# A change to a kernel

A Trainium2 kernel in Tile. Each change is traced through the code before it is run; then its result is given, and at the end why.

## The inputs

From the reference program:

~~~python
D_MODEL = 1024
BATCH = 1
SEQ = 256
DEPTH = 2
CONV_DIM = 512
CONV_WIDTH = 3
RET_HEADS = 4
RET_HEAD_DIM = 128
RET_DIM = RET_HEADS * RET_HEAD_DIM
GLA_HEADS = 4
GLA_KEY_HEAD_DIM = 64
GLA_VAL_HEAD_DIM = 128
GLA_KEY_DIM = GLA_HEADS * GLA_KEY_HEAD_DIM
GLA_VAL_DIM = GLA_HEADS * GLA_VAL_HEAD_DIM
GLA_GATE_RANK = 16
GLA_GATE_TAU = 16.0
N_BRANCHES = 3
CHUNK = 64
D_FF = (((8 * D_MODEL + 2) // 3 + 255) // 256) * 256
ROPE_BASE = 10000.0
EPS = 1e-6
IN_COLS = 3 * CONV_DIM + 4 * RET_DIM + 2 * GLA_KEY_DIM + 2 * GLA_VAL_DIM + GLA_GATE_RANK + N_BRANCHES * D_MODEL
GRID_W = 64
CTX_LEN = 256
CONV_K = 31
MLSTM_HEADS = 4
MLSTM_DIM = 1024
MLSTM_HEAD_DIM = MLSTM_DIM // MLSTM_HEADS
MLSTM_CHUNK = 64
M_INIT = -1e30
ATTN_HEADS = 8
ATTN_KV_HEADS = 2
ATTN_GROUP = ATTN_HEADS // ATTN_KV_HEADS
ATTN_HEAD_DIM = 64
ATTN_DIM = ATTN_HEADS * ATTN_HEAD_DIM
KV_DIM = ATTN_KV_HEADS * ATTN_HEAD_DIM
Q_BLOCK = 128
ROPE_THETA = 10000.0
D_FF_2 = 2816
FFN_CONV_K = 3
N_BRANCH = 3
def setup_inputs(seed=0):
    out = dict(first_inputs(seed))
    for name, value in second_inputs(seed + 1).items():
        if name != "x":
            out[name + "_2"] = value
    return out
def setup_inputs(seed=0):
    import zlib
    import numpy as np
    out = dict(_drawn_inputs(seed))
    spreads = {}
    factors = {'ada_b_2': 4.141,
     'norm1_w_2': 8.0,
     'norm2_w_2': 8.0,
     'branch_gate_b_2': 8.0,
     'conv_dw_b_2': 8.0,
     'conv_ln_w_2': 8.0,
     'conv_ln_b_2': 8.0,
     'mlstm_norm_w_2': 8.0,
     'q_norm_w_2': 8.0,
     'k_norm_w_2': 8.0,
     'ffn_conv_b_2': 8.0}
    for name, (base, spread) in spreads.items():
        noise = np.random.default_rng([zlib.crc32(name.encode()), seed]).standard_normal(out[name].shape)
        drawn = base * np.exp(spread * noise) if base else spread * noise
        out[name] = jnp.asarray(drawn.astype(out[name].dtype))
    for name, factor in factors.items():
        out[name] = (out[name] * factor).astype(out[name].dtype)
    return out
~~~

## The kernel

This version passes the check below. Parts that the changes do not touch are left out, as marked.

~~~python
import math
from contextlib import ExitStack
import numpy as np
import concourse.bass as bass
from concourse import mybir
F32 = mybir.dt.float32
F32R = mybir.dt.float32r
I32 = mybir.dt.int32
U8 = mybir.dt.uint8
AF = mybir.ActivationFunctionType
ALU = mybir.AluOpType
AX = mybir.AxisListType
SEQ = 256
D = 1024
NK = 8
EPS = 1e-6
MAGIC = 12582912.0
# ... lines 18 to 24 stand in the diff
GQ, GK, GV, GR, GA, GT = 3584, 3840, 4096, 4608, 5120, 5136
X, C, BOTH = (0,), (1,), (0, 1)
def _bits(value, width, count):
    from fractions import Fraction
    parts, rest = [], Fraction(value)
    for _ in range(count):
        if rest == 0:
            parts.append(0.0)
            continue
        e = math.floor(math.log2(abs(float(rest))))
        q = Fraction(2) ** (e - width + 1)
        part = (abs(rest) // q) * q * (1 if rest > 0 else -1)
        parts.append(float(part))
        rest -= part
    return parts
def _two_pi():
    from fractions import Fraction
    return 2 * Fraction(31415926535897932384626433832795028841971693993751058209749445923, 10**64)
class Vectors:
    def __init__(self):
        self.at, self.cols, self.n = {}, [], 0
    def add(self, name, a):
        a = np.asarray(a)
        if a.ndim == 1:
            a = a.reshape(-1, 128)
        self.at[name] = (self.n, a.shape[0])
        self.n += a.shape[0]
        self.cols.append(a)
    def array(self):
        return np.ascontiguousarray(np.concatenate(self.cols, 0).T)
class Stream:
    def __init__(self, total):
        self.specs, self.at, self.off, self.total = [], {}, 0, total
    def add(self, *spec):
        if spec not in self.at:
            self.at[spec] = self.off
            self.specs.append(spec)
            self.off += 128 * spec[3] * spec[5]
            assert self.off <= self.total
        return self.at[spec]
    def array(self, inputs):
        assert self.off == self.total, (self.off, self.total)
        out = np.empty(self.total, np.float32)
        at = 0
        for name, l, r0, kt, c0, width in self.specs:
            n = 128 * kt * width
            w = inputs[name][l, r0 : r0 + 128 * kt]
            if isinstance(c0, tuple):
                w = np.concatenate([w[:, c : c + n_] for c, n_ in c0], 1)
            else:
                w = w[:, c0 : c0 + width]
            out[at : at + n].reshape(128, kt, width)[:] = w.reshape(kt, 128, width).transpose(1, 0, 2)
            at += n
        return out
class Kern:
    TEMPS = set(
        "acc sq xw r2 mn ab E ql kl on yt cu cy ang kk k1 x1 gm ga fc ft dp lns ct cg qn kd pT pr pre lf F m nA mh adr fc s1".split()
    )
# ... lines 83 to 89 stand in the diff
        self.taps = taps or {}
        self.parts = parts
# ... lines 92 to 98 stand in the diff
        self.ada_run = self.ada_steps()
        self.ada_done = self.ada_goal = 0
        self.beats = 0
    def nm(self, s):
        self.uid += 1
        return f"{s}{self.uid}"
    def u(self, name, dt=F32, n=512):
        if name in self.TEMPS:
            t = self.p_t.tile([128, 512], dt, tag="t", name=self.nm(name))
        else:
            t = self.p_u.tile([128, 512], dt, tag="u", name=self.nm(name))
        return t if n == 512 else t[:, 0:n]
    def uh(self, name, dt=F32):
        t = self.halves.pop((name, dt), None)
        if t is not None:
            return t[:, 256:512]
        t = self.halves[name, dt] = self.u(name, dt)
        return t[:, 0:256]
    def un(self, name, n, dt=F32):
        return self.u(name, dt) if n == 512 else self.uh(name, dt)
    def bu(self, name, dt=F32):
        return self.p_p.tile([128, 512], dt, tag="mp", name=self.nm(name))
    def hu(self, name, dt=F32R):
        return self.p_h.tile([128, 512], dt, tag="h", name=self.nm(name))
    def sm(self, name, n=16):
        return self.p_s.tile([128, 16], F32, tag="s", name=self.nm(name))[:, 0:n]
    def mm(self, name):
        return self.p_ps.tile([128, 512], F32, tag="mm", name=self.nm(name))
    def aux(self, name):
        return self.p_aux.tile([128, 512], F32, tag="aux", name=self.nm(name))
    def pv(self, name):
        return self.p_pv.tile([128, 512], F32, tag="pv", name=self.nm(name))
    def col(self, name, i=0):
        at, n = self.vec.at[name]
        return self.vecs[:, at + i : at + i + 1]
    def cols(self, name):
        at, n = self.vec.at[name]
        return self.vecs[:, at : at + n]
    def tap(self, name, ap):
        if name in self.taps:
            self.nc.sync.dma_start(self.taps[name], ap)
    def load(self, at, n, stream="stream"):
        if at == 0 and stream == "stream" and self.early is not None:
            raw, self.early = self.early, None
            return raw
        with self.tc.high_priority(offset=self.PRE_DMA):
            raw = self.p_w.tile([128, 1024], F32, tag="raw", name=self.nm("raw"), bufs=self.RAW)[:, 0:n]
            self.nc.sync.dma_start(raw, self.d[stream][at : at + 128 * n].rearrange("(p n) -> p n", p=128))
        return raw
    def halve(self, raw, n):
        nc = self.nc
        with self.tc.high_priority(offset=self.PRE_SPLIT):
# ... lines 151 to 159 stand in the diff
        raw = self.load(self.stream.add(name, l, r0, kt, c0, width), n)
        return [t.rearrange("p (k c) -> p k c", k=kt) for t in self.halve(raw, n)]
    def mmT(self, out, w, xh, xl, cs=slice(0, 128), first=True, last=True, mid=None):
        wh, wl = w
        kt = len(xh)
        mm = self.nc.tensor.matmul
        for k in range(kt):
            mm(out, wh[:, k, cs], xh[k], start=first and k == 0, stop=False)
        for k in range(kt):
            if mid and k == kt // 2:
                mid()
            mm(out, wl[:, k, cs], xh[k], start=False, stop=False)
        for k in range(kt):
            mm(out, wh[:, k, cs], xl[k], start=False, stop=last and k == kt - 1)
    def mmK(self, out, w, xh, xl, first=True, last=True):
        wh, wl = w
        kt = len(xh)
        mm = self.nc.tensor.matmul
        for k in range(kt):
            mm(out, xh[k], wh[:, k, :], start=first and k == 0, stop=False)
        for k in range(kt):
            mm(out, xh[k], wl[:, k, :], start=False, stop=False)
        for k in range(kt):
            mm(out, xl[k], wh[:, k, :], start=False, stop=last and k == kt - 1)
    def rsqrt(self, y, x, n):
        V = self.nc.vector
        t = self.sm("rst", n)
        V.tensor_scalar(y.bitcast(I32), x.bitcast(I32), 1, None, ALU.logical_shift_right)
        V.tensor_scalar(y.bitcast(I32), y.bitcast(I32), -1, 0x5F3759DF, ALU.mult, ALU.add)
        for _ in range(3):
            V.tensor_tensor(out=t, in0=y, in1=y, op=ALU.mult)
            V.scalar_tensor_tensor(t, t, -0.5, x, ALU.mult, ALU.mult)
            V.scalar_tensor_tensor(y, t, 1.5, y, ALU.add, ALU.mult)
# ... lines 193 to 210 left out
        V = nc.vector
        ps = self.aux("st")
        n = parts[0].shape[-1] // 128
        for i, p in enumerate(parts):
            for tt in range(n):
                nc.tensor.matmul(ps[:, 2 * tt : 2 * tt + 2], p[:, tt * 128 : (tt + 1) * 128], mean_ones, start=i + tt == 0, stop=i == len(parts) - 1 and tt == n - 1)
        return self.rs_diags(ps[:, 0 : 2 * n : 2])
    def rs_pair(self, x, scale):
        V = self.nc.vector
        n = x.shape[-1]
        h, y, t = self.sm("ms", n), self.sm("rs", n), self.sm("rst", n)
        V.tensor_scalar(h, x, -0.5 * scale, -0.5 * EPS, ALU.mult, ALU.add)
        V.tensor_scalar(y.bitcast(I32), h.bitcast(I32), -0.5, float(0x5F3759DF - 0x40000000 - 0x400000), ALU.mult, ALU.add)
        for _ in range(3):
            for tt in range(n):
                c = slice(tt, tt + 1)
                V.scalar_tensor_tensor(t[:, c], y[:, c], h[:, c], y[:, c], ALU.mult, ALU.mult)
            V.scalar_tensor_tensor(y, t, 1.5, y, ALU.add, ALU.mult)
        return y
    def rs_diags(self, x):
        self.rsy = y = self.rs_pair(x, 1.0)
        dg = [self.dgt() for _ in range(x.shape[-1])]
        for tt in range(len(dg)):
            self.nc.vector.tensor_scalar(dg[tt], self.ident, y[:, tt : tt + 1], None, ALU.mult)
        return dg
    def spread(self, dg):
        ps = self.aux("rsb")
        for t in range(len(dg)):
            self.nc.tensor.matmul(ps[:, t * 128 : (t + 1) * 128], self.ones, dg[t], start=True, stop=True)
        return ps[:, 0 : 128 * len(dg)]
    def setup(self, es):
        tc, nc, d = self.tc, self.nc, self.d
        MS = bass.MemoryType
        self.PRE_DMA, self.PRE_SPLIT, self.PRE_SOON, self.PRE_NORM = 600, 80, 150, 300
        self.p_c = es.enter_context(tc.tile_pool(name="pc", bufs=1))
# ... lines 246 to 252 stand in the diff
        self.p_k = pool("pk", 1)
        self.p_v = pool("pv", 5)
        self.p_kc = pool("pkc", 4)
        self.p_p = pool("pp", 4)
        self.p_z = pool("pz", 2)
        self.p_g2 = pool("pg2", 2)
        self.p_ps = es.enter_context(tc.tile_pool(name="pps", bufs=3, space=MS.PSUM))
        self.p_aux = es.enter_context(tc.tile_pool(name="paux", bufs=3, space=MS.PSUM))
        self.p_pv = es.enter_context(tc.tile_pool(name="ppv", bufs=2, space=MS.PSUM))
        c = self.p_c
        self.xc = c.tile([128, 8, 512], F32, name="xc")
        self.vecs = c.tile([128, self.vec.n], F32, name="vecs")
        self.c2 = c.tile([128, 16], F32, name="c2")
        with tc.high_priority(offset=5000):
            nc.sync.dma_start(self.vecs[:, 0:8], d["vecs"][:, 0:8])
            for j in range(4):
                nc.sync.dma_start(self.x_pair(j), d["xT"][256 * j : 256 * j + 256].rearrange("(k p) t -> p k t", p=128))
                if j == FIRST and "b1" in self.parts:
                    self.early = self.load(self.stream.add("w_in", 0, 0, 3, ((GV, 256), (GA, 16)), 272), 816)
        nc.scalar.dma_start(self.c2, d["c2"])
        nc.scalar.dma_start(self.vecs[:, 8:], d["vecs"][:, 8:])
        self.mats = c.tile([128, 128], F32, name="mats")
        nc.scalar.dma_start(self.mats, d["ident"])
        self.ident = self.mats
        self.one256 = c.tile([128, 256], F32, name="one256")
        nc.gpsimd.memset(self.one256, 1.0)
        self.ones = self.one256[:, 0:128]
        self.m1024 = c.tile([128, 2], F32, name="m1024")
        nc.gpsimd.memset(self.m1024, 1.0 / 1024)
        self.modc = c.tile([128, 8, 46], F32, name="modc")
        nc.gpsimd.memset(self.modc, 0.0)
        self.pick = c.tile([128, 16], F32, name="pick")
        nc.vector.tensor_reduce(self.pick, self.ident.rearrange("p (j r) -> p r j", j=4)[:, 0:16], AX.X, ALU.add)
# ... lines 286 to 290 left out
        nc.scalar.activation(th, c2, AF.Tanh, scale=0.5)
# ... lines 292 to 345 left out
    def b1_tables(self):
# ... lines 347 to 349 left out
        V = nc.vector
# ... lines 351 to 358 left out
        def rnd(dst, src, scale):
            V.tensor_scalar(dst, src, scale, MAGIC, ALU.mult, ALU.add)
            V.tensor_scalar(dst, dst, MAGIC, None, ALU.subtract)
# ... lines 362 to 364 left out
        A = _bits(big, 5, 9)
# ... lines 366 to 405 left out
    def b1_norm(self, wname):
        A, V = self.nc.scalar, self.nc.vector
        st = {}
        hl = [(self.u("xh", F32R), self.u("xl", F32R)) for _ in range(4)]
        with self.tc.high_priority(offset=self.PRE_NORM):
            for j, (hi, lo) in enumerate(hl):
                for a in range(2):
                    sl, k = slice(a * 256, a * 256 + 256), 2 * j + a
                    A.activation(hi[:, sl], self.xc[:, k, 0:256], AF.Copy, scale=self.col(wname, k))
        with self.soon():
            for j, (hi, lo) in enumerate(hl):
                for a in range(2):
                    sl, k = slice(a * 256, a * 256 + 256), 2 * j + a
                    V.scalar_tensor_tensor(lo[:, sl], self.xc[:, k, 0:256], self.col(wname, k), hi[:, sl].bitcast(F32), ALU.mult, ALU.subtract)
        self.later("norm", self.b1_norm_rest(wname, st))
        return (*self.pairs(hl), st)
    def b1_norm_rest(self, wname, st):
        A, V = self.nc.scalar, self.nc.vector
# ... lines 424 to 435 left out
                A.activation(t[:, a * 256 : a * 256 + 256], self.xc[:, 2 * j + a, 0:256], AF.Copy, scale=self.col(wname, 2 * j + a))
            xw.append(t)
        yield from self.until(now + self.T2)
        hl = [(self.hu("hh"), self.hu("hl")) for _ in range(4)]
        with self.tc.high_priority(offset=self.PRE_NORM):
            rs = self.spread(dg)
            st["rs"] = self.u("rsc", n=256)
            A.activation(st["rs"], rs, AF.Copy)
            for j in range(4):
                v3 = xw[j].rearrange("p (a t) -> p a t", a=2)
                V.tensor_tensor(out=v3, in0=rs[:, None, :].to_broadcast([128, 2, 256]), in1=v3, op=ALU.mult)
                A.activation(hl[j][0], xw[j], AF.Copy)
            for j in range(4):
                V.tensor_tensor(out=hl[j][1], in0=xw[j], in1=hl[j][0].bitcast(F32), op=ALU.subtract)
        st["HL"] = self.pairs(hl)
        yield
    def scaled(self, out, ps, st, by=1.0):
        rs = st["rs"][:, None, :].to_broadcast([128, 2, 256])
        v3 = lambda t: t.rearrange("p (a t) -> p a t", a=2)
        self.nc.vector.scalar_tensor_tensor(v3(out), v3(ps), by, rs, ALU.mult, ALU.mult)
    def b1_post(self, wname, proj):
        nc = self.nc
        A, V, G = nc.scalar, nc.vector, nc.gpsimd
        ms = []
        def pairs():
            for j in range(4):
                ps = proj(j)
                t = self.gu("mo")
                with self.tc.high_priority(offset=self.PRE_NORM):
                    yield ps.rearrange("p (a t) -> p a t", a=2)
                    for a in range(2):
                        A.activation(t[:, a * 256 : a * 256 + 256], ps[:, a * 256 : a * 256 + 256], AF.Copy, scale=self.col(wname, 2 * j + a))
                ms.append(t.rearrange("p (a t) -> p a t", a=2))
# ... lines 469 to 475 stand in the diff
        add = lambda e, j: e.tensor_tensor(out=self.x_pair(j), in0=ms[j], in1=self.x_pair(j), op=ALU.add)
        with self.tc.high_priority(offset=self.PRE_NORM):
            mult(0)
            mult(1)
            add(G, 1)
            add(V, 0)
            mult(2)
            add(G, 2)
            mult(3)
            add(V, 3)
    def hl(self, src, name, scale=None, new=None):
        nc = self.nc
        hi, lo = [(new or self.u)(name + x, F32R) for x in "hl"]
        if scale is None:
            nc.scalar.activation(hi, src, AF.Copy)
            nc.vector.tensor_tensor(out=lo, in0=src, in1=hi.bitcast(F32), op=ALU.subtract)
        else:
            nc.scalar.activation(hi, src, AF.Copy, scale=scale)
            nc.vector.scalar_tensor_tensor(lo, src, scale, hi.bitcast(F32), ALU.mult, ALU.subtract)
        return hi, lo
    def b1_pairT(self, l, c0, H, L, name="w_in"):
        ps = self.mm("pj")
        if name in ("w_out", "w_out_2"):
            ws = [self.chunk(name, l, 0, 8, c0 + a * 128, 128) for a in range(2)]
            for k in (slice(0, 6), slice(6, 8)):
                for a, (wh, wl) in enumerate(ws):
                    self.mmT(ps[:, a * 256 : a * 256 + 256], (wh[:, k], wl[:, k]), H[k], L[k], first=k.start + a == 0, last=k.stop + a == 9)
                self.tick()
            return ps
        for a in range(2):
            w = self.chunk(name, l, 0, 8, c0 + a * 128, 128)
            self.mmT(ps[:, a * 256 : a * 256 + 256], w, H, L)
            self.tick()
# ... lines 509 to 512 left out
        ps = self.mm("pk")
# ... lines 514 to 521 left out
        ps = [bank("pk"), bank("pk")]
# ... lines 523 to 530 left out
        ps = self.aux("ga")
# ... lines 532 to 535 left out
        ps = self.mm("dn")
# ... lines 537 to 543 left out
    def silu_gate(self, ps, name="sg"):
        nc = self.nc
        t = self.u(name)
        nc.scalar.activation(t, ps, AF.Tanh, scale=0.5)
        nc.vector.scalar_tensor_tensor(t, t, 1.0, ps, ALU.add, ALU.mult)
        return t
    def b1_layer(self, l, ahead):
        nc = self.nc
        V, A, G, T = nc.vector, nc.scalar, nc.gpsimd, nc.tensor
# ... lines 553 to 558 left out
        self.drain("norm")
        H, L = st["HL"]
# ... lines 561 to 587 left out
        self.drain("conv")
        for nm, c0 in (("q", RQ), ("k", RK)):
            for g in range(2):
# ... lines 591 to 593 left out
                bc = lambda t, lo=0, hi=128: t[lo:hi, None, :].to_broadcast([hi - lo, 2, 256])
                v = lambda t, lo=0, hi=128: t[lo:hi].rearrange("p (a t) -> p a t", a=2)
# ... lines 596 to 598 left out
                G.tensor_tensor(out=t1, in0=t1, in1=t2, op=ALU.add)
# ... lines 600 to 607 left out
        for g in range(2):
# ... lines 609 to 613 left out
            G.memset(z[:, :, 0:2], 0.0)
# ... lines 615 to 624 left out
            yA.append(self.hl(y, "ya"))
        macc = [None] * 4
        def gates(b, j):
            ps = self.b1_pairT(l, GT + 1024 * b + 256 * j, H, L)
            t = self.gu("gt")
            A.activation(t, ps, AF.Tanh, scale=0.5)
            return t
        def branch(b, j, y, gt):
# ... lines 633 to 642 left out
            else:
                (V if b == 2 else G).tensor_tensor(out=macc[j], in0=macc[j], in1=gt, op=ALU.add)
# ... lines 645 to 647 left out
        self.drain("ret")
        for j in range(4):
            branch(1, j, yB, gB[j])
            if j == 0:
                gB.append(gates(1, 3))
        gC = [gates(2, j) for j in range(3)]
        self.drain("gla")
        mh, ml = [], []
        for j in range(4):
            branch(2, j, yC, gC[j])
            if j == 0:
                gC.append(gates(2, 3))
            hi, lo = self.u("mgh", F32R), self.u("mgl", F32R)
            A.activation(hi, macc[j], AF.Copy, scale=0.5)
            V.scalar_tensor_tensor(lo, macc[j], 0.5, hi.bitcast(F32), ALU.mult, ALU.subtract)
            for a in range(2):
                mh.append(hi[:, a * 256 : a * 256 + 256])
                ml.append(lo[:, a * 256 : a * 256 + 256])
        self.b1_post(f"norm_mix_post{l}", lambda j: self.b1_pairT(l, 256 * j, mh, ml, "w_out"))
        self.tap(f"b1mix{l}", self.xc)
        self.ada_phase(1 + l)
        H, L, st = self.b1_norm(f"norm_ffn_pre{l}")
        ah, al = [], []
        first = [self.b1_pairT(l, 256 * j, H, L, n) for j, n in ((0, "w_ffn_gate"), (0, "w_ffn_up"), (1, "w_ffn_gate"))]
        self.drain("norm")
        H, L = st["HL"]
        for j in range(B1_FF // 2):
            pg = first[2 * j] if j < 2 else self.b1_pairT(l, 256 * j, H, L, "w_ffn_gate")
            if j < 2:
                t = self.u("s2")
                self.scaled(t, pg, st)
                pg = t
            s = self.silu_gate(pg, "s1")
            pu = self.b1_pairT(l, 256 * j, H, L, "w_ffn_up") if j else first[1]
# ... lines 682 to 688 stand in the diff
        if l:
            self.ada_end()
        ahead()
        def down(j):
            ps = self.down(l, j, ah, al, "w_ffn_down")
            if j == 3 and l == 0:
                self.ada_end()
            return ps
        self.b1_post(f"norm_ffn_post{l}", down)
        self.tap(f"b1ffn{l}", self.xc)
    def gla_decay(self, l, ga, gla):
        nc = self.nc
        V, A, T = nc.vector, nc.scalar, nc.tensor
        a2 = self.a2[:, l]
        t = self.u("ga", n=256)
        A.activation(t[0:16], self.turned(ga), AF.Copy)
        ga = t
        yield
        pl = self.aux("gl")
        for a in range(2):
            T.matmul(pl[:, a * 256 : a * 256 + 256], a2[:, a * 128 : a * 128 + 128], ga[0:16], start=True, stop=True)
        mn, ab = self.u("mn"), self.u("ab")
        for a in range(2):
            sl = slice(a * 256, a * 256 + 256)
            A.activation(ab[:, sl], pl[:, sl], AF.Abs, bias=self.col(f"gla_b{l}", a))
            V.tensor_scalar(mn[:, sl], pl[:, sl], self.col(f"gla_b{l}", a), 0.0, ALU.add, ALU.min)
        A.activation(ab, ab, AF.Exp, scale=-1.0)
        A.activation(ab, ab, AF.Ln, bias=1.0)
        V.tensor_tensor(out=mn, in0=mn, in1=ab, op=ALU.subtract)
        cum = self.u("cum")
        for a in range(2):
            sl = slice(a * 256, a * 256 + 256)
            V.tensor_tensor_scan(cum[:, sl], self.one256, mn[:, sl], 0.0, ALU.mult, ALU.add)
        gla["cum"] = cum
        yield
    def gla_scores(self, gla):
        nc = self.nc
        V, A, G, T = nc.vector, nc.scalar, nc.gpsimd, nc.tensor
# ... lines 727 to 731 left out
        for i, h in enumerate(lv):
            if h is None:
                q, k = gq, gk
            else:
# ... lines 736 to 739 left out
                V.tensor_tensor(out=e4, in0=c4, in1=c4[:, :, h - 1 : h].to_broadcast([128, 2 * n, 2 * h]), op=ALU.subtract)
# ... lines 741 to 744 left out
                G.tensor_tensor(out=k, in0=gk, in1=e, op=ALU.mult)
# ... lines 746 to 769 left out
    def gn_finish(self, o_tok, wname, sg, center, name, res):
        nc = self.nc
        V, A, T = nc.vector, nc.scalar, nc.tensor
        on = []
        for tt in range(2):
# ... lines 775 to 777 left out
            if center:
# ... lines 779 to 781 left out
                V.tensor_tensor(out=c3, in0=o3, in1=mu[:, :, None].to_broadcast([128, 4, 128]), op=ALU.subtract)
# ... lines 783 to 795 left out
        for g in range(2):
# ... lines 797 to 802 left out
            hi, lo = self.u(name + "h", F32R), self.u(name + "l", F32R)
            for a in range(2):
                sl = slice(a * 256, a * 256 + 256)
                w = self.col(wname, 2 * g + a)
                A.activation(hi[:, sl], t[:, sl], AF.Copy, scale=w)
                V.scalar_tensor_tensor(lo[:, sl], t[:, sl], w, hi[:, sl].bitcast(F32), ALU.mult, ALU.subtract)
            res.append((hi, lo))
            yield
    def ret_scores(self, rot, st):
        nc = self.nc
        V, T = nc.vector, nc.tensor
        st["P"] = []
        for h in range(4):
# ... lines 816 to 821 left out
            p = self.bu("rp")
# ... lines 823 to 826 left out
    def ret_out(self, l, st, rv, sgr, out):
        T = self.nc.tensor
# ... lines 829 to 840 left out
    def gla_out(self, l, st, gv, sgg, out):
        T = self.nc.tensor
# ... lines 843 to 865 left out
    def drain(self, lane):
        for g in self.lanes[lane]:
            for _ in g:
                self.now += 1
        self.lanes[lane] = []
# ... lines 871 to 892 left out
        V = nc.vector
# ... lines 894 to 915 left out
    def b2_norm(self, key, l, i, s, at=(4, 6), both=False, keep=None):
        nc = self.nc
        V, A = nc.vector, nc.scalar
# ... lines 919 to 935 left out
        if not both:
            H, L = self.pairs([(self.hu("hh"), self.hu("hl")) for _ in range(4)])
        else:
            if s:
                kc = lambda: self.p_kc.tile([128, 512], F32R, tag="kc", name=self.nm("kc"))
                self.shared = [self.hu("hh") for _ in range(8)], [self.hu("hl") if k < 4 else kc() for k in range(8)]
            H, L = [[t[:, c] for t in ts] for ts in self.shared]
# ... lines 943 to 949 left out
        for k in range(8):
            x = xw[k // 2][:, k % 2 * 256 : k % 2 * 256 + 256]
            V.scalar_tensor_tensor(L[k], x, b(k), H[k].bitcast(F32), ALU.add, ALU.subtract)
# ... lines 953 to 957 left out
        ps = self.mm("pj")
# ... lines 959 to 989 left out
    def tok(self, l, c0, S):
        if len(S) == 1:
            return {S[0]: self.b1_tok(l, c0, *self.feats(S), "w_in_2")}
        H, L = self.shared
# ... lines 994 to 1003 left out
    def split(self, units, S, scale, new):
        A, V = self.nc.scalar, self.nc.vector
        m = 2 // len(S)
        H, L = [], []
        for i, t in enumerate(units):
            hi, lo = new("yh", F32R), self.u("yl", F32R)
            n = m if callable(scale) else 1
            for b in range(n):
                sl = slice(512 * b // n, 512 * (b + 1) // n)
                sc = scale(i * m + b) if callable(scale) else scale
                A.activation(hi[:, sl], t[:, sl], AF.Copy, scale=sc)
                V.scalar_tensor_tensor(lo[:, sl], t[:, sl], sc, hi[:, sl].bitcast(F32), ALU.mult, ALU.subtract)
            for b in range(m):
                sl = slice(512 * b // m, 512 * (b + 1) // m)
                H.append(hi[:, sl])
                L.append(lo[:, sl])
        return H, L
    def pairs(self, hl):
        H, L = [], []
        for hi, lo in hl:
            for a in range(2):
                H.append(hi[:, a * 256 : a * 256 + 256])
                L.append(lo[:, a * 256 : a * 256 + 256])
# ... lines 1027 to 1031 left out
        for ps in self.proj(l, 512 + 256 * g, S, X):
# ... lines 1033 to 1036 left out
        for u, ps in enumerate(self.proj(l, 256 * g, S, X)):
# ... lines 1038 to 1042 left out
    def conv_taps(self, l, g, S, z, dw):
        nc = self.nc
        V, A, G = nc.vector, nc.scalar, nc.gpsimd
        both = len(S) == 2
        for u in range(len(z)):
            d0, d1 = (self.gu if both else self.u)("dw"), self.u("dv")
            dw.append(d0)
            for unit, sl, a in self.blocks(S):
# ... lines 1051 to 1057 left out
                A.activation(v(d1[:, sl]), src(CD), AF.Copy, scale=w(CD))
                for t in range(1, CD):
                    V.scalar_tensor_tensor(v(d0[:, sl]), src(t), w(t), v(d0[:, sl]), ALU.mult, ALU.add)
                    q = CD + t
                    if q < CK:
                        p = self.u("dp") if both else self.uh("dp")
                        A.activation(v(p), src(q), AF.Copy, scale=w(q))
                        G.tensor_tensor(out=d1[:, sl], in0=d1[:, sl], in1=p, op=ALU.add)
# ... lines 1066 to 1070 left out
    def conv_norm(self, l, S, dw):
        nc = self.nc
        V, A, G, T = nc.vector, nc.scalar, nc.gpsimd, nc.tensor
        both = len(S) == 2
        s = self.u("lns")
        G.tensor_tensor(out=s, in0=dw[0], in1=dw[1], op=ALU.add)
# ... lines 1077 to 1092 left out
        for i, t in enumerate(dw):
# ... lines 1094 to 1099 left out
            else:
                G.tensor_tensor(out=parts[-1], in0=parts[-1], in1=sq, op=ALU.add)
# ... lines 1102 to 1118 left out
        A, V = self.nc.scalar, self.nc.vector
# ... lines 1120 to 1130 left out
    def attn_heads(self, i, q, y, nh, s):
        V, G = self.nc.vector, self.nc.gpsimd
        a4 = lambda t: t[:, 0 : 2 * nh * 64].rearrange("p (s h d) -> p s h d", s=2, h=nh)
        a3 = lambda t: t[:, 0 : 2 * nh * 64].rearrange("p (h d) -> p h d", d=64)
        V.tensor_tensor(out=a3(q), in0=a3(q), in1=y[:, :, None].to_broadcast([128, 2 * nh, 64]), op=ALU.mult)
        if s == 1:
            G.tensor_tensor(out=a3(q), in0=a3(q), in1=self.wrow[i][:, None, :].to_broadcast([128, 2 * nh, 64]), op=ALU.mult)
            return
        r = self.u("sq")
        tb = lambda cs, lo, hi: self.tabs[:, i, cs, :, None, lo:hi].to_broadcast([128, 2, nh, hi - lo])
        G.tensor_tensor(out=a4(r)[:, :, :, 0:32], in0=a4(q)[:, :, :, 32:64], in1=tb(1, 0, 32), op=ALU.mult)
        G.tensor_tensor(out=a4(r)[:, :, :, 32:64], in0=a4(q)[:, :, :, 0:32], in1=tb(1, 32, 64), op=ALU.mult)
        V.tensor_tensor(out=a4(q), in0=a4(q), in1=tb(0, 0, 64), op=ALU.mult)
        V.tensor_tensor(out=a4(q), in0=a4(q), in1=a4(r), op=ALU.add)
    def attn_keys(self, l, S):
        return {s: self.attn_key(s, ps) for s, ps in self.tok(l, 1024 + 3072 + 1024 + 16 + 512, S).items()}
    def attn_key(self, s, ps):
        nc = self.nc
        A, G, T = nc.scalar, nc.gpsimd, nc.tensor
# ... lines 1150 to 1159 left out
        for r in range(2):
            G.tensor_copy(kd.rearrange("p (s h r d) -> p s h r d", s=2, h=2, r=2)[:, :, :, r, :], k4)
# ... lines 1162 to 1171 left out
    def attn_queries(self, l, S):
        nc = self.nc
        A, T = nc.scalar, nc.tensor
# ... lines 1175 to 1199 left out
    def attention(self, qT, kv, out, pool, scores):
        nc = self.nc
        V, A, T = nc.vector, nc.scalar, nc.tensor
        nk = 2 * len(kv)
        for i in range(4):
            c = i // 2
            hi, lo = out(i)
# ... lines 1207 to 1239 left out
            A.activation(hi, po[:, 0:256], AF.Copy)
            V.tensor_tensor(out=lo, in0=po[:, 0:256], in1=hi.bitcast(F32), op=ALU.subtract)
    def soon(self):
        return self.tc.high_priority(offset=self.PRE_SOON)
    def dgt(self):
        return self.p_s.tile([128, 128], F32, tag="dg", name=self.nm("dg"), bufs=4)
# ... lines 1246 to 1253 left out
    def mlstm_gate_rows(self, l, s, m, cols, rows):
        nc = self.nc
        V, A, G, T = nc.vector, nc.scalar, nc.gpsimd, nc.tensor
        pre = self.uh("pre")
        at, _ = self.vec.at[f"mlstm_gate_b{l}"]
# ... lines 1259 to 1267 left out
        A.activation(ab, ab, AF.Exp, scale=-1.0)
        A.activation(ab, ab, AF.Ln, bias=1.0)
        V.tensor_tensor(out=lf, in0=lf, in1=ab, op=ALU.subtract)
        F, a, m, Am = self.uh("F")[0:36], self.uh("F")[0:36], self.uh("m")[0:36], self.uh("m")[0:36]
        for t in (F, Am):
            G.memset(t, 0.0)
# ... lines 1274 to 1286 left out
        V.tensor_tensor(out=a, in0=pi_, in1=F, op=ALU.subtract)
# ... lines 1288 to 1290 left out
        if rows is not None:
            V.tensor_tensor(out=m, in0=F, in1=Am, op=ALU.add)
            G.memset(rows.bitcast(F32), 0.0)
            A.activation(rows[0:36], Am, AF.Copy)
            V.tensor_tensor(out=rows[64:100], in0=Am, in1=rows[0:36].bitcast(F32), op=ALU.subtract)
# ... lines 1296 to 1309 left out
        A = nc.scalar
        k = []
        for ps in self.proj(l, 2048 + h * 256, S, self.feats(S)):
# ... lines 1313 to 1333 left out
        for ps in self.proj(l, 1024 + h * 256, S, X):
            q.append(self.u("mq"))
            nc.vector.tensor_copy(q[-1], ps)
        ps = self.proj(l, 4096 + h * 256, S, X)
# ... lines 1338 to 1344 left out
    def mlstm_scan(self, h, q, og, own, rows, other):
        nc = self.nc
        V, A, T = nc.vector, nc.scalar, nc.tensor
# ... lines 1348 to 1352 left out
        A.activation(nA, pb, AF.Copy, scale=-1.0)
        sets = ([other] if other else []) + [own]
        P = []
        for k, v, cols in sets:
# ... lines 1357 to 1362 left out
            for dr in range(2):
                p = self.bu("mp")
# ... lines 1365 to 1420 left out
        ps = self.aux("mt")
# ... lines 1422 to 1426 left out
    def gu(self, name, dt=F32):
# ... lines 1428 to 1430 left out
    def b2_mixer(self, l, ahead):
        nc = self.nc
        V, A, G = nc.vector, nc.scalar, nc.gpsimd
# ... lines 1434 to 1438 left out
        def head(h, T):
# ... lines 1440 to 1445 left out
            T = tuple(s for s in T if s in S)
# ... lines 1447 to 1456 left out
        def gate(b, j):
            g = []
            for u, ps in enumerate(self.proj(l, GT + 1024 * b + 256 * j, S, self.feats(S))):
                new = self.gu if l or b != 1 or j == 0 else self.u
# ... lines 1461 to 1466 left out
        def branch(b, j, Y, name, g):
            for u, ps in enumerate(self.proj(l, 256 * j, S, Y, name)):
                t = g[u]
                V.scalar_tensor_tensor(t, t, 1.0, ps, ALU.add, ALU.mult)
                if b != 1:
                    m = macc[j][u]
                    (V if b == 2 else G).tensor_tensor(out=m, in0=m, in1=t, op=ALU.add)
# ... lines 1474 to 1483 left out
        feats = lambda key: self.drain("norm")
        feats(1)
        self.later("norm", self.b2_norm("x", l, 0, 0, (3, 4) if l else (3, 5), True))
# ... lines 1487 to 1506 left out
        def attend():
            for s in S[::-1]:
                kvs = [kv[1]] if s else [kv[1], kv[0]]
                self.later("attc" if s else "attn", self.attention(qT[s], kvs, out_att(s), self.u if l else self.bu if s else self.vu, self.aux if l or s else self.pv))
# ... lines 1511 to 1513 left out
        self.drain("mlstm")
        Y = [], []
        for h in range(4):
            new = self.u if l else self.vu if h < 2 else self.bu
# ... lines 1518 to 1521 left out
                gs.append(gate(1, j + 2))
            branch(1, j, Y, "w_mlstm_out_2", gs[j])
        if not l:
            attend()
        self.drain("conv")
        Y = self.split(dw, S, 0.5, self.u)
        gs = [gate(0, j) for j in range(2)]
        for j in range(4):
            if j in (1, 2):
                gs.append(gate(0, j + 1))
            branch(0, j, Y, "w_conv_out_2", gs[j])
        gs = [gate(2, j) for j in range(2)]
        self.drain("attc")
        self.drain("attn")
        Y = [], []
        for i in sorted(yatt):
            for y, t in zip(Y, yatt[i]):
                y.extend([t] if not l else [t[:, 0:256], t[:, 256:512]])
        M = [], []
        for j in range(4):
            if j in (1, 2):
                gs.append(gate(2, j + 1))
            branch(2, j, Y, "w_attn_out_2", gs[j])
            for a, b in zip(M, self.split(macc[j], S, 0.5, self.u if l else self.vu if j < 2 else self.bu)):
                a.extend(b)
        for s in S[::-1]:
            Ms = [[t[:, s * 256 : s * 256 + 256] for t in ts] for ts in M] if not l else M
            for j in range(4):
                self.b2_residual(l, s, j, self.b2_pairT(l, 256 * j, *Ms, "w_out_2"), 16)
            ahead(s)
    def b2_residual(self, l, s, j, ps, gi):
        for a in range(2):
            k = 2 * j + a
# ... lines 1555 to 1573 stand in the diff
        A, V, T = self.nc.scalar, self.nc.vector, self.nc.tensor
        H, L = [], []
        with self.tc.high_priority(offset=self.PRE_NORM):
            for j in range(4):
                hi = self.p_v.tile([128, 2, 258], F32R, tag="v", name=self.nm("xh"))
                sh = self.mods[:, l, 24 + 2 * j : 26 + 2 * j, 0:1]
                A.activation(hi[:, :, 256:257], sh, AF.Copy)
                V.tensor_tensor(out=hi[:, :, 257:258], in0=sh, in1=hi[:, :, 256:257].bitcast(F32), op=ALU.subtract)
                H += [hi[:, a] for a in range(2)]
                lo = self.bu("xl", F32R)
                L += [lo[:, a * 256 : a * 256 + 256] for a in range(2)]
            for k in range(8):
                A.activation(H[k][:, 0:256], self.xc[:, k, 0:256], AF.Copy, scale=self.m1[:, 1, 0, k : k + 1])
            for k in range(8):
                V.scalar_tensor_tensor(L[k], self.xc[:, k, 0:256], self.m1[:, 1, 0, k : k + 1], H[k][:, 0:256].bitcast(F32), ALU.mult, ALU.subtract)
        out = {}
        for i, f in enumerate(tiles):
            ps = out[f] = (self.pv if i < 2 else self.mm)("pj")
            wh, wl = self.chunk("ffn_w_up_2", l, 0, 8, 128 * f, 128)
            for k in range(8):
                T.matmul(ps[:, 0:258], wh[:, k], H[k], start=k == 0, stop=False)
            for k in range(8):
                T.matmul(ps[:, 0:256], wh[:, k], L[k], start=False, stop=False)
            for k in range(8):
                T.matmul(ps[:, 0:258], wl[:, k], H[k], start=False, stop=k == 7)
            self.tick()
        return out
    def b2_ffn(self, l):
        A, V = self.nc.scalar, self.nc.vector
        rs, act = [], []
        self.later("norm", self.b2_norm("x", l, 1, 0, FAT, keep=rs))
        first = self.b2_first(l, (0, 1, 22, 23))
        self.drain("norm")
        H, L = self.norms["x"]
        views = [(a, lambda t, a=a: t[:, a * 256 : a * 256 + 256]) for a in range(2)]
        for j in range(11):
            c = []
            for f in (2 * j, 22 + 2 * j):
                if j == 0:
                    ps = self.u("fr")
                    for a, v in views:
                        p, m = first[f + a], self.sm("fs", 4)
                        V.tensor_tensor(out=v(ps), in0=p[:, 0:256], in1=rs[0], op=ALU.mult)
                        A.activation(m[:, 0:2], p[:, 256:258], AF.Copy, accum_out=m[:, 2:3])
                        A.activation(v(ps), v(ps), AF.Identity, bias=m[:, 2:3])
                else:
                    ps = self.b2_pairT(l, 128 * f, H, L, "ffn_w_up_2")
                c.append(self.u("fc"))
                self.ffn_conv(l, f, ps, c[-1], views)
            act.append(self.hl(self.ffn_gate(*c), "fa", 0.5))
        H, L = self.pairs(act)
        for j in range(4):
            ps = self.down(l, j, H, L, "ffn_w_down_2")
            self.b2_residual(l, 0, j, ps, 40)
            self.nc.sync.dma_start(self.d["outT"][256 * j : 256 * j + 256].rearrange("(k p) t -> p k t", p=128), self.x_pair(j))
    def b2_ffn_both(self, l, latent, prep, ahead):
        V = self.nc.vector
        both, parts = slice(0, 512), [slice(0, 256), slice(256, 512)]
        H, L = self.shared
        act = []
        def ticks(n):
            for _ in range(n):
                self.tick()
                self.ada_beat()
        def up(f, sl, t):
            ps = self.mm("pj")
            n = (sl.stop - sl.start) // 256
            w = self.chunk("ffn_w_up_2", l, 0, 8, 128 * f, 128)
            self.mmT(ps[:, sl], w, [h[:, sl] for h in H], [h[:, sl] for h in L])
            self.ffn_conv(l, f, ps, t, [(0, lambda t: t[:, sl].rearrange("p (s t) -> p s t", s=n))])
            ticks(n)
        def gate(a, g):
            i, m = len(act), len(act) % 11
            if i < 11:
                new = self.gu if m < 3 else self.bu if m < 5 else self.u
            else:
                new = self.u if m < 5 or m == 10 else self.gu if m < 8 else self.bu
            act.append(self.hl(self.ffn_gate(a, g), "fa", 0.5, new))
        def tile(i):
            t = [self.u("fc") for _ in range(2)]
            for f, x in zip((i, 22 + i), t):
                up(f, both, x)
            gate(*t)
        def down(r0, j, s=None):
            ps = [self.mm("dn")]
            if s is None:
# ... lines 1660 to 1676 left out
                    x = self.xc[:, k, parts[s]]
                    V.scalar_tensor_tensor(x, ps[a][:, parts[s]], self.mods[:, l, 40 + k, s : s + 1], x, ALU.mult, ALU.add)
        early = [[self.u("fk") for _ in range(2)] for _ in range(3)]
        for i in range(3):
            for f, x in zip((i, 22 + i), early[i]):
                up(f, parts[1], x)
        latent()
        for i in range(3):
            for f, x in zip((i, 22 + i), early[i]):
                up(f, parts[0], x)
            gate(*early[i])
        for i in range(3, 12):
            tile(i)
        for j in range(4):
            down(0, j)
        for i in range(12, 22):
            tile(i)
        prep()
        for j in range(4):
            down(11, j, 1)
        ahead()
        for j in range(4):
            down(11, j, 0)
    def b2_start(self):
        self.b2_setup()
        self.b2_prep(0)
        self.later("norm", self.b2_norm("c", 0, 0, 1, both=True))
    def b2(self):
        def ahead(*a):
            self.later("norm", self.b2_norm(*a))
        def prep():
            self.ada_end()
            self.b2_prep(1)
# ... lines 1710 to 1716 stand in the diff
        self.tap("b2ffn0", self.xc)
        self.b2_mixer(1, lambda s: None)
        self.tap("b2mix1", self.xc)
        self.b2_ffn(1)
    def run(self, es):
        tc, nc = self.tc, self.nc
        self.setup(es)
        with tc.high_priority(offset=5000):
            nc.scalar.activation(self.sm("warm", 2), self.m1024, AF.Copy)
        if "b1" in self.parts:
            self.b1_setup()
            for l in range(2):
                self.b1_layer(l, self.b2_start if l and "b2" in self.parts else lambda: None)
        if "b2" in self.parts:
            self.b2()
        else:
            nc.sync.dma_start(self.d["outT"].rearrange("(k p) t -> p k t", p=128), self.xc[:, :, 0:256])
def vectors(i):
    v = Vectors()
    v.add("norm_mix_pre0", i["norm_mix_pre"][0])
    inv = (10000.0 ** -(np.arange(64) / 64)).astype(np.float32)
    v.add("inv_freq", np.concatenate([inv, inv]))
    def rows(a):
        z = np.zeros((a.shape[1], 128), np.float32)
        z[:, : a.shape[0]] = a.T
        return z
    for l in range(2):
        for n in ("norm_mix_pre", "norm_mix_post", "norm_ffn_pre", "norm_ffn_post", "ret_gn_w", "gla_gn_w"):
            if f"{n}{l}" not in v.at:
                v.add(f"{n}{l}", i[n][l])
        v.add(f"conv_w{l}", i["conv_w"][l].reshape(-1))
        v.add(f"gla_b{l}", i["gla_b_a"][l])
        v.add(f"ada_b{l}", i["ada_b_2"][l])
# ... lines 1750 to 1797 left out
def build(inputs, taps=None, parts=("b1", "b2")):
# ... lines 1799 to 1817 left out
    d["stream"] = nc.dram_tensor("stream", [stream.total], F32, kind="ExternalInput").ap()
# ... lines 1819 to 1824 left out
    with tile.TileContext(nc) as tc:
        with ExitStack() as es:
            Kern(tc, d, vec, stream, ada, tp, parts).run(es)
# ... lines 1828 to 1836 left out
~~~

## The check

Each version is built for the chip and then run in the instruction-level simulator with its race detector on. The run must end, and the outputs must be finite and agree with the reference within bounds. A version can fail by a data race, a semaphore race, a deadlock, NaN or inf, wrong values, a read of memory that it has not written, or a refusal by the build. The simulator fills memory that was never written with NaN and refuses most reads of bytes that still belong to an earlier tile. Tile gives a tile its slot at its first write; tiles of one tag take their slots in the order in which the code first writes them, while other ready work may be reordered; a deadlock over slots is found when the kernel is built.

## Change 1, to the kernel above

~~~diff
--- before.py
+++ after.py
@@ -18,7 +18,7 @@
 B1_FF = 22
 B2_FF = 22
 CK = 31
-CD = 21
+CD = 25
 FIRST = 1
 FAT = (1, 2)
 CU, CB, CC, RQ, RK, RV, RG = 0, 512, 1024, 1536, 2048, 2560, 3072
@@ -83,7 +83,6 @@
     ADA = 4
     T1, T2 = 2, 4
     RAW = 5
-    SPARE = 3
     def __init__(self, tc, d, vec, stream, ada_stream, taps=None, parts=("b1", "b2")):
         self.tc, self.nc, self.d, self.vec = tc, tc.nc, d, vec
         self.stream, self.ada_stream = stream, ada_stream
@@ -92,7 +91,6 @@
         self.uid = 0
         self.halves = {}
         self.norms = {}
-        self.spare = 0
         self.shared = self.early = None
         self.now = 0
         self.lanes = {"norm": [], "ret": [], "gla": [], "conv": [], "attn": [], "attc": [], "mlstm": []}
@@ -151,9 +149,7 @@
             hi = self.p_w.tile([128, 1024], F32R, tag="whi", name=self.nm("whi"))[:, 0:n]
             lo = self.p_w.tile([128, 1024], F32R, tag="wlo", name=self.nm("wlo"))[:, 0:n]
             nc.scalar.activation(hi, raw, AF.Copy)
-            e = nc.gpsimd if self.spare else nc.vector
-            self.spare = max(self.spare - 1, 0)
-            e.tensor_tensor(out=lo, in0=raw, in1=hi.bitcast(F32), op=ALU.subtract)
+            nc.vector.tensor_tensor(out=lo, in0=raw, in1=hi.bitcast(F32), op=ALU.subtract)
         return hi, lo
     def chunk(self, name, l, r0, kt, c0, width):
         n = kt * width
@@ -246,7 +242,7 @@
         self.p_w = es.enter_context(tc.tile_pool(name="pw", bufs=3))
         self.p_s = es.enter_context(tc.tile_pool(name="psm", bufs=11))
         self.p_h = es.enter_context(tc.tile_pool(name="ph", bufs=12))
-        self.p_u = es.enter_context(tc.tile_pool(name="pu", bufs=22))
+        self.p_u = es.enter_context(tc.tile_pool(name="pu", bufs=20))
         self.p_t = es.enter_context(tc.tile_pool(name="pt", bufs=7))
         self.p_g = es.enter_context(tc.tile_pool(name="pg", bufs=6))
         pool = lambda n, b: es.enter_context(tc.tile_pool(name=n, bufs=b))
@@ -469,7 +465,6 @@
         parts = self.squares(pairs(), False)
         with self.tc.high_priority(offset=self.PRE_NORM):
             dg = self.rs_cols(parts, self.m1024)
-        self.spare = self.SPARE
         with self.tc.high_priority(offset=self.PRE_NORM):
             rs = self.spread(dg)
         mult = lambda j: V.tensor_tensor(out=ms[j], in0=rs[:, None, :].to_broadcast([128, 2, 256]), in1=ms[j], op=ALU.mult)
@@ -682,7 +677,7 @@
             V.tensor_tensor(out=s, in0=pu, in1=s, op=ALU.mult)
             if j == 0:
                 self.scaled(s, s, st)
-            hi, lo = self.hl(s, "f", 0.5)
+            hi, lo = self.hl(s, "f", 0.5, self.bu if j < 2 else self.u)
             for a in range(2):
                 ah.append(hi[:, a * 256 : a * 256 + 256])
                 al.append(lo[:, a * 256 : a * 256 + 256])
@@ -1555,19 +1550,17 @@
             x = self.xc[:, k, s * 256 : s * 256 + 256]
             self.nc.vector.scalar_tensor_tensor(x, ps[:, a * 256 : a * 256 + 256], self.mods[:, l, gi + k, s : s + 1], x, ALU.mult, ALU.add)
     def ffn_conv(self, l, f, ps, t, views):
-        V, A, G = self.nc.vector, self.nc.scalar, self.nc.gpsimd
-        e = self.u("fc")
+        V, A = self.nc.vector, self.nc.scalar
         for i, v in views:
             w = lambda k: self.col(f"ffn_conv_w{l}", k * 44 + f + i)
             A.activation(v(t), v(ps), AF.Identity, scale=w(1), bias=self.col(f"ffn_conv_b{l}", f + i))
             V.scalar_tensor_tensor(v(t)[..., 1:256], v(ps)[..., 0:255], w(0), v(t)[..., 1:256], ALU.mult, ALU.add)
-            A.activation(v(e)[..., 0:255], v(ps)[..., 1:256], AF.Copy, scale=w(2))
-            G.tensor_tensor(out=v(t)[..., 0:255], in0=v(e)[..., 0:255], in1=v(t)[..., 0:255], op=ALU.add)
+            V.scalar_tensor_tensor(v(t)[..., 0:255], v(ps)[..., 1:256], w(2), v(t)[..., 0:255], ALU.mult, ALU.add)
     def ffn_gate(self, a, g):
-        V, A, G = self.nc.vector, self.nc.scalar, self.nc.gpsimd
+        V, A = self.nc.vector, self.nc.scalar
         th = self.u("ft")
         A.activation(th, g, AF.Tanh, scale=0.5)
-        G.tensor_tensor(out=a, in0=a, in1=g, op=ALU.mult)
+        V.tensor_tensor(out=a, in0=a, in1=g, op=ALU.mult)
         V.scalar_tensor_tensor(th, th, 1.0, a, ALU.add, ALU.mult)
         return th
     def b2_first(self, l, tiles):
@@ -1710,7 +1703,7 @@
         if "b1" not in self.parts:
             self.ada_prep()
             self.b2_start()
-        self.b2_mixer(0, lambda s: (self.drain("norm"), ahead("x", 0, 1, 0, (2, 3), True)) if s == 0 else ahead("c", 0, 1, 1, (4, 6), True))
+        self.b2_mixer(0, lambda s: (self.drain("norm"), ahead("x", 0, 1, 0, (3, 5), True)) if s == 0 else ahead("c", 0, 1, 1, (4, 6), True))
         self.tap("b2mix0", self.xc)
         self.ada_phase(4)
         self.b2_ffn_both(0, lambda: self.drain("norm"), prep, lambda: ahead("c", 1, 0, 1, (4, 6), True))
~~~

### Trace

1. The diff in order.
 - `CD` goes from 21 to 25, moving the conv tap split between VectorE and ScalarE plus GpSimd.
 - `SPARE`, `self.spare` and the engine choice in `halve` go; every `lo` split of a weight chunk is now on `nc.vector`.
 - Pool `pu` goes from 22 to 20 slots of [128, 512] fp32, 2 KiB per partition each.
 - `self.spare = self.SPARE` in `b1_post` goes.
 - In `b1_layer`'s FFN, `hl(s, "f", 0.5, ...)` draws from `self.bu` (pool `pp`, tag `mp`, 4 slots) for j < 2 and from `self.u` afterwards.
 - `ffn_conv` loses its scratch `e` (tag `t`) and does the third tap with one VectorE op.
 - `ffn_gate`'s product moves from GpSimd to VectorE.
 - One `ahead` call has its `at` pair changed from (2, 3) to (3, 5).

2. Conv taps. Does every tap from 0 to 30 still get used once? `d1` starts with `src(CD)`, tap 25. The loop `for t in range(1, CD)` adds taps 1 to 24 to `d0`, and `q = CD + t` with `if q < CK` gives 26 to 30 for t = 1 to 5. At t = 6, q = 31 and the branch is skipped. Tap 0 must start `d0` in left-out lines, whose use of `CD` cannot be seen. The number of `uh("dp")` calls falls from 9 to 5 per block, odd both times, so the half-tile pairing keeps its parity: `halves.pop` hands the second half out on the next call.

3. `spare`. Is any reader left? The printed uses were in `halve`, `__init__` and `b1_post`, all removed together. The VectorE subtract reads `raw` and `hi`, both SBUF at partition 0, and writes SBUF `lo`. The operands are legal, and Tile puts in the waits.

4. `ffn_conv`. The centre tap writes all of `v(t)` from `v(ps)` by ScalarE. VectorE then adds to columns 1 to 255, and lastly to 0 to 254 with `v(ps)[..., 1:256]`, `w(2)` and `v(t)[..., 0:255]`. Output and third operand are the same range, so it is elementwise in place. The Trainium skill's page on PSUM allows a VectorE instruction one tensor input from PSUM; here only `ps` can be one, `t` is SBUF and `w(2)` is a pointer scalar, which does not count. For j = 0 in `b2_ffn`, `ps` is the SBUF tile `fr`; both inputs start at partition 0, the same quadrant. The arithmetic is the same sum. Tag `t` has one fewer tile live per call, so pressure there falls.

5. `ffn_gate`. `a` and `g` are both `fc` tiles in SBUF; VectorE multiplies into `a` and then reads it for `th`. Tile orders the read after the write. This closes.

6. Slots in the `b1` FFN. With `B1_FF = 22` the loop runs 11 times, two tiles (`fh`, `fl`) each. Neither name stands in `TEMPS`, so `u` gives tag `u`.
 - Before: 22 tiles in 22 slots, all held until the last `down`.
 - After: j = 0 and j = 1 take 4 `mp` slots out of 4; j = 2 to 10 take 9 × 2 = 18 slots of 20.
 `s1` is a temp; `s2` and `rsc` are `u` tiles whose printed uses end by j = 1. The earlier `mp` tiles `rp` belong to the retention stage, drained by `self.drain("ret")`, well before. So the smaller pool is matched here by the move to `bu`. Whether `b2_start` touches `mp` in left-out lines cannot be told.

7. Are there other places that filled all 22? `b2_ffn_both` picks its own pools. For i < 11, m < 3 is `gu`, m = 3, 4 is `bu`, and m = 5 to 10 is `u`: 6 × 2 = 12 tiles, beside the 6 `fk` tiles at most, 18. For i ≥ 11, m < 5 or m = 10 is again 12 of `u`; the first group is read by `down(0, j)` before it. These fit 20 by the printed counts.

8. `b2_ffn(1)`, the last stage: `act.append(self.hl(self.ffn_gate(*c), "fa", 0.5))`. No fourth argument, so `(new or self.u)` is `self.u`. The names are `fah` and `fal`; `TEMPS` holds `fc` and `ft` but neither of these, so both take tag `u`. `for j in range(11)`:
 - j = 0: tiles 1 and 2, with `fr` tiles passing through.
 - j = 5: tiles 11 and 12.
 - j = 9: tiles 19 and 20; all 20 slots are now held, even if nothing else is in the pool.
 - j = 10: `fah` is tile 21 and needs a slot.
 With 22 slots the same count is exactly 22, which fits the passing version.

9. Can a slot come free before tile 21 is written? `H, L = self.pairs(act)` makes 22 half-views of each, and `for j in range(4): ps = self.down(l, j, H, L, "ffn_w_down_2")` takes all of them. The body of `down` is partly left out, but its bank is `self.mm("dn")`, and the lists passed are the whole 22 contraction tiles. Tile 1 is released only after its last reader, in the fourth `down`.

10. Could the scheduler run early parts of the four `down` calls ahead of tile 21? Tag `mm` has 3 banks. The fourth `dn` needs a bank that an earlier `dn` gives back, which happens after `b2_residual` reads that bank's finished sum. A finished sum needs k = 20 and 21, that is, tiles 21 and 22. So tile 21 waits for tile 1, tile 1 for the fourth `down`, that for a finished first `down`, and that for tile 21. The cycle closes whatever the reordering. No other `u` release helps, since the 20 slots hold only `fa` tiles.

11. The `at` pair (3, 5). It is passed to `b2_norm` as schedule points; the lines that use it are left out. `latent` drains the `norm` lane before the latent halves are used, so the generator is run to its end in any case.

12. Weighing. Memory shrinks by 4 KiB per partition, operands are legal and the sums agree. The one certain fault is step 8: 22 tiles held at once in a 20-slot tag, with a cycle that no order breaks. `b1_layer` was given `bu` for four of its tiles and `b2_ffn` was not. Slot deadlocks are found when the kernel is built, so this should be met before any value is computed. The forecast is a deadlock.

Verdict before the run: it deadlocks (chance of passing: 4 in 100).

### Result

The version deadlocked.

~~~text
DeadlockException: Deadlock detected!
Tile fah4241_27246 (needed by I-27248, InstActivation from kernel.py::488) is waiting for a slot of tag 'u' of pool 'pu' (bufs=20); all of that tag's slots are held by fah4051_25806, fah4070_25950, fah4089_26094, fah4108_26238, fah4127_26382, fah4146_26526, fah4165_26670, fah4184_26814, fah4203_26958, fah4222_27102, fal4052_25807, fal4071_25951, fal4090_26095, fal4109_26239, fal4128_26383, fal4147_26527, fal4166_26671, fal4185_26815, fal4204_26959, fal4223_27103.
Tile whi4279_27569 (needed by I-27571, InstActivation from kernel.py::151) is waiting for a slot of tag 'whi' of pool 'pw' (bufs=3); all of that tag's slots are held by whi4257_27373, whi4260_27397, whi4276_27545.
Tile raw4294_27715 (needed by I-27716, InstDMACopy from kernel.py::144) is waiting for a slot of tag 'raw' of pool 'pw' (bufs=5); all of that tag's slots are held by raw4278_27567, raw4282_27595, raw4285_27625, raw4288_27655, raw4291_27685.
If the tiles on a line above must be live at the same time, raise bufs= for their tag or give some of them another tag.
  line 1827, in kernel: nc, arrays = build(inputs)
  line 1818, in build: with tile.TileContext(nc) as tc:
~~~

## Trying a fix

Steps 8 to 10 found it: `fah4241` is their tile 21, held out of `pu` (bufs=20) by ten `fah` and ten `fal`. The `whi` and `raw` lines look like prefetch queued behind. A repair must move two tiles; `bu` for j < 2 mirrors `b1_layer`.

~~~diff
--- before.py
+++ after.py
@@ -1614,5 +1614,5 @@
                 c.append(self.u("fc"))
                 self.ffn_conv(l, f, ps, c[-1], views)
-            act.append(self.hl(self.ffn_gate(*c), "fa", 0.5))
+            act.append(self.hl(self.ffn_gate(*c), "fa", 0.5, self.bu if j < 2 else self.u))
         H, L = self.pairs(act)
         for j in range(4):
~~~

Four `fa` tiles go to tag `mp`, leaving 18 in the 20 slots of tag `u`. The four `xl` tiles of `b2_first` fill `mp` first, but their last readers are the matmuls whose banks j = 0 consumes, so those slots come free without any `fa` tile. Remaining risks are other holders of either tag in left-out lines, and a race or wrong value that the build failure hid. A pass is expected. Chance of passing: 92 in 100.

The patched version passed the check.

The pass confirms the count of 18 tiles on tag `u` and 4 on `mp`, and that no other holder of either tag closes a cycle in this build. The patch cures the fault: two trips draw from another pool. Moving tiles was not the only way, as "A repair must move two tiles" has it: the message also offers a larger `bufs`, which would take back the smaller pool. It gives up no part of the change, and the printed lines show no second place to mend. The `CD`, `spare` and `(3, 5)` hunks ran only together, and the patched version was not run on a chip.

## Why change 1 failed

Tiles of one tag that must be live at the same time cannot exceed its `bufs`; the message states that rule, and the build applies it while it orders the instructions. In the earlier kernel the line in `b2_ffn` was protected by a pool that had exactly as many slots as the eleven trips keep tiles. Nothing was to spare, so any cut to `pu` needed at least as many of these tiles moved to another tag or released earlier.

On a chip. The build stops while the instructions are being ordered, so no program exists and nothing reaches a chip.

The trace in hindsight. Step 8 decided it, with steps 9 and 10 closing the cycle.

Step 2 is too broad in "the number of `uh("dp")` calls falls from 9 to 5 per block": where `both` holds, the line takes `self.u("dp")`, and no half-tile pairing is involved.

Step 5 is false in "`a` and `g` are both `fc` tiles": in `gate(*early[i])` they are `fk` tiles from tag `u`. They too lie in SBUF, so its conclusion stands.

Step 7 is false in "the first group is read by `down(0, j)` before it": `for i in range(3, 12)` runs the call with i = 11 first, so two more `u` tiles join the 12, making 14, still under 20.

Steps 2, 6, 9 and 11 leaned partly on left-out lines. The patched version's pass settles the tap split, the `bu` use in `b1_layer` and the `(3, 5)` pair for the check.

To carry over. When a pool's `bufs` is lowered, count, wherever code keeps tiles until a later reader, how many of that tag must be live at once. A site moved to another pool in one function does not cover a second function with the same 22-tile pattern.
